# A change to a kernel

A Trainium2 kernel in Tile. Each change is traced through the code before it is run; then its result is given, and at the end why.

## The inputs

From the reference program:

~~~python
D_MODEL = 1024
BATCH = 1
SEQ = 1024
DEPTH = 1
DEC_BATCH = 8
DEC_SEQ = 4
PAST_LEN = 512
PAGE_SIZE = 128
A_HEADS = 8
A_HEAD_DIM = 64
A_WIDTH = A_HEADS * A_HEAD_DIM
Q_BLOCK = 128
B_HEADS = 4
B_HEAD_DIM = 128
B_WIDTH = B_HEADS * B_HEAD_DIM
CONV_W = 4
MLSTM_CHUNK = 64
D_FF = 4 * D_MODEL
N_MOD = 6
RMS_EPS = 1e-6
NEG_INF = -1e30
kernel_name = 'fox_mlstm_hybrid_step'
_drawn_inputs = setup_inputs
def setup_inputs(seed: int = 0) -> dict:
    key = jax.random.key(seed)
    ks = jax.random.split(key, 32)
    f32 = jnp.float32
    n_pages = PAST_LEN // PAGE_SIZE
    n_used = DEC_BATCH * n_pages
    n_phys = n_used + n_used // 4
    n_in = _n_in()
    def nrm(k, shape, s):
        return jax.random.normal(k, shape, f32) * s
    page_table = jax.random.permutation(ks[0], n_phys)[:n_used].reshape(DEC_BATCH, n_pages).astype(jnp.int32)
    return {
        'x_prompt': nrm(ks[1], (BATCH, SEQ, D_MODEL), 1.0),
        'x_sample': nrm(ks[2], (DEC_BATCH, DEC_SEQ, D_MODEL), 1.0),
        'cache_k': nrm(ks[3], (DEPTH, n_phys, PAGE_SIZE, A_HEADS, A_HEAD_DIM), 1.0),
        'cache_v': nrm(ks[4], (DEPTH, n_phys, PAGE_SIZE, A_HEADS, A_HEAD_DIM), 1.0),
        'cache_logf': jax.nn.log_sigmoid(2.0 + nrm(ks[5], (DEPTH, n_phys, PAGE_SIZE, A_HEADS), 1.0)),
        'page_table': page_table,
        'state_C': nrm(ks[6], (DEPTH, DEC_BATCH, B_HEADS, B_HEAD_DIM, B_HEAD_DIM), 0.3),
        'state_n': nrm(ks[7], (DEPTH, DEC_BATCH, B_HEADS, B_HEAD_DIM), 0.3),
        'state_m': nrm(ks[8], (DEPTH, DEC_BATCH, B_HEADS), 1.0),
        'state_conv': nrm(ks[9], (DEPTH, DEC_BATCH, CONV_W - 1, 2 * B_WIDTH), 1.0),
        'c_prompt': nrm(ks[10], (BATCH, D_MODEL), 1.0),
        'c_sample': nrm(ks[11], (DEC_BATCH, D_MODEL), 1.0),
        'w_ada': nrm(ks[12], (DEPTH, D_MODEL, N_MOD * D_MODEL), 0.5 * D_MODEL ** -0.5),
        'b_ada': nrm(ks[13], (DEPTH, N_MOD * D_MODEL), 0.02),
        'g_pre_mix': 1.0 + nrm(ks[14], (DEPTH, D_MODEL), 0.02),
        'g_post_mix': 1.0 + nrm(ks[15], (DEPTH, D_MODEL), 0.02),
        'g_pre_mlp': 1.0 + nrm(ks[16], (DEPTH, D_MODEL), 0.02),
        'g_post_mlp': 1.0 + nrm(ks[17], (DEPTH, D_MODEL), 0.02),
        'w_in': nrm(ks[18], (DEPTH, D_MODEL, n_in), D_MODEL ** -0.5),
        'b_fox_f': 2.0 + nrm(ks[19], (DEPTH, A_HEADS), 0.5),
        'b_ml_i': nrm(ks[20], (DEPTH, B_HEADS), 0.1),
        'b_ml_f': jnp.linspace(3.0, 6.0, B_HEADS, dtype=f32)[None, :] + nrm(ks[21], (DEPTH, B_HEADS), 0.1),
        'conv_w': nrm(ks[22], (DEPTH, CONV_W, 2 * B_WIDTH), CONV_W ** -0.5),
        'conv_b': nrm(ks[23], (DEPTH, 2 * B_WIDTH), 0.02),
        'w_proj_a': nrm(ks[24], (DEPTH, A_WIDTH, D_MODEL), A_WIDTH ** -0.5),
        'w_proj_b': nrm(ks[25], (DEPTH, B_WIDTH, D_MODEL), B_WIDTH ** -0.5),
        'w_out': nrm(ks[26], (DEPTH, D_MODEL, D_MODEL), D_MODEL ** -0.5),
        'w_up': nrm(ks[27], (DEPTH, D_MODEL, D_FF), D_MODEL ** -0.5),
        'w_down': nrm(ks[28], (DEPTH, D_FF, D_MODEL), D_FF ** -0.5),
    }
def setup_inputs(seed=0):
    import zlib
    import numpy as np
    out = dict(_drawn_inputs(seed))
    spreads = {}
    factors = {'cache_logf': 2.725, 'g_post_mix': 22.652, 'g_pre_mlp': 96.44, 'g_post_mlp': 114.016}
    for name, (base, spread) in spreads.items():
        noise = np.random.default_rng([zlib.crc32(name.encode()), seed]).standard_normal(out[name].shape)
        drawn = base * np.exp(spread * noise) if base else spread * noise
        out[name] = __import__('jax').numpy.asarray(drawn.astype(out[name].dtype))
    for name, factor in factors.items():
        out[name] = (out[name] * factor).astype(out[name].dtype)
    return out
~~~

## The kernel

This version passes the check below. Parts that the changes do not touch are left out, as marked.

~~~python
from contextlib import ExitStack, contextmanager, nullcontext
import concourse.bass as bass
import concourse.tile as tile
from concourse import mybir
from concourse.masks import make_identity
from concourse._compat import with_exitstack
F32 = mybir.dt.float32
F32R = mybir.dt.float32r
BF16 = mybir.dt.bfloat16
I32 = mybir.dt.int32
U32 = mybir.dt.uint32
AF = mybir.ActivationFunctionType
ALU = mybir.AluOpType
PSUM = bass.MemoryType.PSUM
DRAM = bass.MemoryType.DRAM
P = 128
D = 1024
NP = 1024
NB = 8
TD = 4
ND = NB * TD
T = NP + ND
CH = ((0, 352), (352, 704), (704, 1056))
TQ = 264
CQ = tuple((a, a + TQ) for a in range(0, T, TQ))
PRE = 4
NPC = 6
NW = 3
TCARGS = {"schedule_with_timeline_sim": True}
X_AT = (0, 1, 1, 1, 0, 0, 0, 6)
GW = 7
EV = ((1, 3),) * 3
CMF = (0,)
RP = (1, 3, 5, 7)
HAT = {5: (0,)}
HO = ((0, 0), (1, 0), (0, 1), (1, 1), (0, 2), (1, 2))
AW = 2
AH, AD = 8, 64
BH, BD = 4, 128
PAST = 512
PAGES = 4
KEYS = PAST + ND
FF = 4096
EPS = 1e-6
NEG = -1e30
KSC = BD ** -0.5
SIG_ORDER = [16, 17, 18, 19] + list(range(16))
G1 = ((0, 1), (1, 2), (2, 3), (3, 4))
ORD = (("u", (0, 1), ((0, 3), (3, 4))), ("d", (0, 1), ()), ("u", (2,), G1), ("d", (2,), ()))
MD = (3, 2)
DH = 2
PRI = {'fd2': 1500, 'fb1': -200, 'fb2': 200, 'fd0': 800, 'fm1': 50, 'mg1': 100, 'fa3': 50, 'mdec': -100, 'mg0': -100, 'md0': 200, 'fd1': -500, 'fa1': 1500, 'ff': 200, 'fdz': 800, 'h00': -200, 'h11': -200, 'h21': 400, 'dx': 50, 'nx': -500}
DH0 = 1
FILL = {'b1': 'sss', 'a0': 'aaa', 'b2': 's', 'a1': '', 'b3': 'ss', 'a2': '', 'a3': 'sssassa', 'dz': 's', 'd0': 's', 'd1': 's', 'd2': '', 'd3': 'a', 'm0': 's', 'm1': 's', 'm2': 'aa', 'm3': 'asaaasaaasaaasaaasaaasaaasaaasaaasaaasaaasaaasaaasaaasaaasaaasaaasaaasaaasaaasaa', 'end': 'sasasasasasasasasasasasasasasasasasasasa'}
def _mark(nc, label):
    pass
@with_exitstack
def hybrid_kernel(ctx: ExitStack, tc: tile.TileContext, ins, outs):
    nc = tc.nc
    pe, act, dve, pool, sp = nc.tensor, nc.scalar, nc.vector, nc.gpsimd, nc.sync
    uid = [0]
    def tl(pl, shape, dt=F32, tag=None, bufs=None):
        uid[0] += 1
        tag = tag or f"u{uid[0]}"
        kw = {} if bufs is None else {"bufs": bufs}
        return pl.tile(list(shape), dt, name=f"{tag}_{uid[0]}", tag=tag, **kw)
    @contextmanager
    def prio(name):
        off = PRI.get(name, 0)
        tc.cur_priority += off
        yield
        tc.cur_priority -= off
    def P_(name, fn, *args):
        with prio(name):
            return fn(*args)
    def f(ap):
        return ap.bitcast(F32)
    def bc(ap, n):
        return ap.broadcast_to(list(ap.shape[:-1]) + [n])
    def tok_tiles(a, b):
        return [(t0, min(t0 + P, b)) for t0 in range(a, b, P)]
    def dram_rows(pr, sm_, t0, t1):
        m = min(max(t0, NP), t1)
        out = [(0, m - t0, pr[t0:m])] if t0 < NP else []
        if t1 > NP:
            out.append((m - t0, t1 - t0, sm_[m - NP:t1 - NP]))
        return out
    x_p = ins["x_prompt"].rearrange("a s d -> (a s) d")
# ... lines 89 to 95 left out
    w_pb = ins["w_proj_b"].rearrange("l k c -> (l k) c")
    w_out = ins["w_out"].rearrange("l k c -> (l k) c")
    w_up = ins["w_up"].rearrange("l k c -> (l k) c")
    w_dn = ins["w_down"].rearrange("l k c -> (l k) c")
# ... lines 100 to 115 left out
    cst = ctx.enter_context(tc.tile_pool(name="cst", bufs=1))
    dr = ctx.enter_context(tc.tile_pool(name="dr", bufs=1, space=DRAM))
    ps = ctx.enter_context(tc.tile_pool(name="ps", bufs=1, space=PSUM))
    work = ExitStack()
    wp = work.enter_context(tc.tile_pool(name="wp", bufs=2))
    fp_ = work.enter_context(tc.tile_pool(name="fp", bufs=1))
    hps = ExitStack()
    hp = hps.enter_context(tc.tile_pool(name="hp", bufs=1, side="right"))
    big = work.enter_context(tc.tile_pool(name="big", bufs=1))
    def slot(role, shape, dt=F32):
        uid[0] += 1
        n, w = {"Pt": (3, KEYS * 2), "PT": (2, T)}.get(role, (1, T))
        t = big.tile([P, w], dt, name=f"{role}_{uid[0]}", tag=role, bufs=n)
# ... lines 129 to 131 left out
        t = t[:shape[0], 0:m]
        if len(shape) == 3:
            t = t.rearrange("p (a b) -> p a b", b=shape[2])
        elif len(shape) == 4:
            t = t.rearrange("p (a b c) -> p a b c", b=shape[2], c=shape[3])
        return t
    PSB = {"g": 3, "s": 2, "t": 2, "o": 1}
    def bank(tag):
        return tl(ps, [P, 512], F32, "ps_" + tag, PSB[tag])
# ... lines 141 to 145 left out
    def load_x(i):
        xt = slot(("QA", "QB", "KA", "KB", "VA", "VB", "vT", "Pt", "Pt")[i], [P, D])
        for r0, r1, src in dram_rows(x_p, x_s, *ttl[i]):
            sp.dma_start(xt[r0:r1], src)
        return xt
    def ada_piece(i):
        return 1 - i // 2 % 2, i // 4, i % 2
    def load_ada(i):
        s_, q, kh = ada_piece(i)
# ... lines 155 to 160 left out
        wr = []
# ... lines 162 to 214 left out
    def split_w(shape, src, fil=False):
        nb = NW
        wr = tl(wp, shape, F32, "wr", nb)
        sp.dma_start(wr, src)
        wh = tl(wp, shape, F32R, "wh", nb)
        wl = tl(wp, shape, F32R, "wl", nb)
        lo_turn[0] += 1
        act.copy(wh, wr)
        (dve if lo_turn[0] % 2 else pool).tensor_sub(wl, wr, f(wh))
        return wh, wl
    def ada_finish(s, k0, n, msb, mod, pt):
        ptv = pt.rearrange("p (a b) -> p a b", b=9)
        for k in range(n):
            pe.matmul(ptv[:, k], msb[:, k * P:(k + 1) * P], sum4, start=True, stop=True)
        dve.tensor_tensor(mod[:, k0:k0 + n], ptv, bc(b_ada_c[:, s * 8 + k0:s * 8 + k0 + n].unsqueeze(2), 9), ALU.add)
# ... lines 230 to 232 left out
    def gain(mod, g, plus):
        dve.scalar_tensor_tensor(mod, mod, plus, bc(g.unsqueeze(2), 9), ALU.add, ALU.mult)
    def ada_first(i):
        s_, q, kh = ada_piece(i)
        wr = ada_w[i]
# ... lines 238 to 250 left out
    def norm_x(i):
        n = ttl[i][1] - ttl[i][0]
        xt = x_l[i]
        sq = slot("stg", [P, D])
        ss = tl(cst, [P, 1], F32, "xss", 3)
        act.activation(sq[:n], xt[:n], AF.Square, accum_out=ss[:n])
        vv = tl(cst, [P, 1], F32, "xvv", 3)
        dve.tensor_scalar(vv[:n], ss[:n], 1.0 / D, EPS, ALU.mult, ALU.add)
        rr = tl(cst, [P, 1], F32, "xrr", 3)
        pool.tensor_tensor(rr[:n], vv[:n], mhalf[:n], ALU.pow)
        dve.tensor_scalar(xt[:n], xt[:n], rr[:n], None, ALU.mult)
        xts.append(xt)
    H = []
# ... lines 264 to 291 left out
    def load_params():
        prow = slot("stg", [120, P])
        act.dma_start(prow[0:48], ins["b_ada"].rearrange("l (r p) -> (l r) p", p=P))
        for i, nm in enumerate(("g_pre_mix", "g_post_mix", "g_pre_mlp", "g_post_mlp")):
            act.dma_start(prow[48 + 8 * i:56 + 8 * i], ins[nm].rearrange("l (r p) -> (l r) p", p=P))
        act.dma_start(prow[80:112], ins["conv_w"].rearrange("l j (r p) -> (l j r) p", p=P))
        act.dma_start(prow[112:120], ins["conv_b"].rearrange("l (r p) -> (l r) p", p=P))
        pt = bank("t")
        pe.transpose(pt[:, :120], prow, ident[:120, :120])
        dve.tensor_copy(prm, pt[:, :120])
# ... lines 302 to 306 left out
        wr = tl(wp, [P, 8, 72], F32, "wr", NW)
# ... lines 308 to 310 left out
        wh = tl(wp, [P, 8, 72], F32R, "wh", NW)
        wl = tl(wp, [P, 8, 72], F32R, "wl", NW)
# ... lines 313 to 322 left out
        for _ in range(X_AT[i]):
# ... lines 324 to 332 left out
    for q, ci in HO:
        while len(xts) < min(9, 3 * ci + 3):
            P_("nx", norm_x, len(xts))
        if (ci, q) not in h_done:
            P_(f"h{ci}{q}", h_part, ci, q)
    def gemm(w, nk, rh, rl, evac, M=P, chunks=CH, bk="g", hook=None):
        wh, wl = w
        for a, b in chunks:
            acc = bank(bk)
            o = acc[:M, :b - a]
            for k in range(nk):
                pe.matmul(o, wh[:, k], rh(k, a, b), start=(k == 0), stop=False)
                pe.matmul(o, wh[:, k], rl(k, a, b), start=False, stop=False)
                last = pe.matmul(o, wl[:, k], rh(k, a, b), start=False, stop=(k == nk - 1))
                if hook:
                    hook(last.ins)
            evac(a, b, o)
    def parts(X):
        return (lambda k, a, b: X[a // 352][0][:, k, :b - a]), (lambda k, a, b: X[a // 352][1][:, k, :b - a])
    h_h, h_l = parts(H)
    def wcol(w, c0, nk=8, k0=0, n=P, fil=False):
        return split_w([P, nk, n], w[k0 * P:(k0 + nk) * P, c0:c0 + n].rearrange("(k p) c -> p k c", p=P), fil)
    def half(w, i):
        return tuple(x[:, :, i * P:(i + 1) * P] for x in w)
    def gemm_h(c0, evac):
        gemm(wcol(w_in, c0), 8, h_h, h_l, evac)
    op = work.enter_context(tc.tile_pool(name="op", bufs=1))
    oT = tl(op, [P, 4, T], F32, "oT", 1)
    dps = ExitStack()
    dp = dps.enter_context(tc.tile_pool(name="dp", bufs=1, side="right"))
# ... lines 363 to 369 left out
    def gather(dst, src, i, b):
        pool.indirect_dma_start(dst, None, src, bass.IndirectOffsetOnAxis(idx[:, i, b:b + 1], 0))
    _mark(nc, "gates")
    d_sg = tl(dr, [20, P, T], F32, "d_sg")
    def sig_unit(i):
        c0 = 3600 + i * P if i < 16 else 3088 + (i - 16) * P
        def evac(a, b, o):
            sg = tl(fp_, [P, 352], F32, "sgo", 2)
            act.activation(sg, o, AF.Sigmoid)
            sp.dma_start(d_sg[i, :, a:b], sg)
        gemm(wcol(w_in, c0, fil=True), 8, h_h, h_l, evac, bk="g")
    def ada_unit(s, q):
        for q2 in range(2):
            ada_quarter(s, q, q2, bank("g"))
    def ada_quarter(s, q, q2, acc):
        c0 = s * D + q * 512 + q2 * 256
        for kh in range(2):
            wr = tl(wp, [P, 4, 256], F32, "wr", NW)
            sp.dma_start(wr, w_ada[kh * 512:(kh + 1) * 512, c0:c0 + 256].rearrange("(k p) c -> p k c", p=P))
            for k in range(4):
                pe.matmul(acc[32 * k:32 * k + 32, 0:256], cs[:, kh * 4 + k], wr[:, k], start=kh == 0, stop=kh == 1)
        msb = tl(fp_, [P, 352], F32, "sgo", 2)[:, 0:256]
        act.copy(msb, acc[:, 0:256])
        ada_finish(s, 4 * q + 2 * q2, 2, msb, mods[s], acc[:, 256:274])
    sigs = [(sig_unit, i) for i in SIG_ORDER]
    adas = [(ada_unit, s_, q_) for s_ in (2, 3, 4, 5) for q_ in (0, 1)]
    def fill(at):
        for c in FILL[at]:
            lst = sigs if c == "s" else adas
            if lst:
                _mark(nc, "fill")
                u = lst.pop(0)
                with prio("f" + at):
                    u[0](*u[1:])
# ... lines 404 to 409 left out
    if True:
        LF = slot("Pt", [72, T])
        gemm(gate_w, 8, h_h, h_l, lambda a, b, o: act.activation(LF[:, a:b], o, AF.Identity, bias=bias), M=72)
        R = 36
        e = slot("Pt", [R, T])
        u = slot("Pt", [R, T])
        L = slot("nF", [R, T])
# ... lines 417 to 428 left out
        on = bc(one[:R, 0:1], NP)
        F = e[:, 0:NP]
# ... lines 431 to 433 left out
        CS = slot("stg", [72, T])
# ... lines 435 to 458 left out
    def dprep():
# ... lines 460 to 474 left out
        A = slot("PT", [P, T])
# ... lines 476 to 480 left out
        B = slot("PT", [P, T])
        LR = B[:64, 0:PAST + TD]
# ... lines 483 to 494 left out
    def qkv(fp):
# ... lines 496 to 500 left out
        QA = slot("QA", [P, NP], F32R)
        QB = slot("QB", [P, NP], F32R)
        def evac_q(a, b, o):
            e_ = min(b, NP)
            n = e_ - a
            act.activation(QA[0:64, a:e_], o[0:64, :n], AF.Copy, scale=0.125)
            act.activation(QB[64:128, a:e_], o[64:128, :n], AF.Copy, scale=0.125)
            dve.scalar_tensor_tensor(QA[64:128, a:e_], o[0:64, :n], 0.125, f(QA[0:64, a:e_]), ALU.mult, ALU.subtract)
            dve.scalar_tensor_tensor(QB[0:64, a:e_], o[64:128, :n], 0.125, f(QB[64:128, a:e_]), ALU.mult, ALU.subtract)
            if b > NP:
                act.activation(qd_h[:, fp], o[:, n:], AF.Copy, scale=0.125)
                dve.scalar_tensor_tensor(qd_l[:, fp], o[:, n:], 0.125, f(qd_h[:, fp]), ALU.mult, ALU.subtract)
# ... lines 513 to 516 left out
        KL = slot("KL", [P, NP], F32R)
        KA = slot("KA", [P, NP], F32R)
        KB = slot("KB", [P, NP], F32R)
# ... lines 520 to 548 left out
        VA = slot("VA", [P, 8, P], F32R)
        VB = slot("VB", [P, 8, P], F32R)
# ... lines 551 to 557 left out
    for fp in range(4):
        heads = nxt
        KL = heads[2]
        _mark(nc, f"attn{fp}")
        if True:
            for hd in range(2):
                Q, K, V = heads[hd]
# ... lines 565 to 625 left out
    if True:
        HK = KEYS // 2
        def dec_scores(g):
            QB = slot("raw", [P, 1024], F32R)
# ... lines 630 to 640 left out
            for b2 in range(2):
# ... lines 642 to 646 left out
                for ft in range(4):
# ... lines 648 to 650 left out
                    KT = slot("Pt", [P, 2, KEYS], F32R)
# ... lines 652 to 665 left out
        def dec_softmax(g, sA, sB, last):
# ... lines 667 to 682 left out
            PD = slot(("stg", "nF")[g % 2], [P, 5, 2, 64], F32R)
# ... lines 684 to 718 left out
        PD = P_("dx", dec_softmax, 0, *sc)
        with tc.issue_after(sc[2]):
            fill("dz")
        for g in range(4):
# ... lines 723 to 727 left out
            if g < 3:
                PD = P_("dx", dec_softmax, g + 1, *sc)
# ... lines 730 to 733 left out
    def merge_1(hook):
        _mark(nc, "merge")
        m1.extend(slot(r, [P, T]) for r in ("QB", "KA", "KB", "nF", "vT", "stg", "Pt", "Pt"))
# ... lines 737 to 742 left out
        def merge_a(ft):
            sp.dma_start(m1[ft], d_sg[ft])
            def evac(a, b, o):
                dve.tensor_tensor(m1[ft][:, a:b], o, m1[ft][:, a:b], ALU.mult)
            return evac
        for ft in range(8):
# ... lines 749 to 754 left out
    ms = mss.enter_context(tc.tile_pool(name="ms", bufs=1, side="right"))
    hb_ = []
    if True:
# ... lines 758 to 764 left out
        def conv(col0, r, role):
            xc = slot("stg", [P, 3 + NP])
            dve.memset(xc[:, 0:3], 0.0)
            def evac(a, b, o):
                e_ = min(b, NP)
                act.copy(xc[:, 3 + a:3 + e_], o[:, :e_ - a])
                if b > NP:
                    act.copy(xd[:, r, :, 3:3 + TD], o[:, e_ - a:].rearrange("p (b t) -> p b t", t=TD))
# ... lines 773 to 780 left out
        def mg(h):
# ... lines 782 to 784 left out
            vT = slot(roles[2], [P, NP])
            def evac(a, b, o):
                e_ = min(b, NP)
                act.copy(vT[:, a:e_], o[:, :e_ - a])
                if b > NP:
                    act.copy(qkd[:, 2, h], o[:, e_ - a:])
# ... lines 791 to 794 left out
        def mrec(h, qT, kT, vT):
# ... lines 796 to 809 left out
            E = slot("Pt", [P, 8, P])
# ... lines 811 to 840 left out
            C = None
            for c in range(8):
# ... lines 843 to 863 left out
                C = Cn
# ... lines 865 to 944 left out
        def mdec_heads():
            pkb, gw, wsb, nT, decay = (mdv[k] for k in ("pkb", "gw", "wsb", "nT", "decay"))
            for h in range(BH):
# ... lines 948 to 954 left out
                pe.transpose(pt[:ND, P:2 * P], kd, ident)
                pe.matmul(pt[:ND, 256:256 + ND], kd, qd, start=True, stop=True)
                act.copy(Vd[:, 0:P], pt[:ND, 0:P])
                kv = tl(mp, [ND, P + ND], F32, "kv", 2)
                act.copy(kv, pt[:ND, P:256 + ND])
                Ed = tl(mp, [ND, ND], F32, "Ed", 2)
                yield
                dve.scalar_tensor_tensor(Ed, pkb[:ND, 0, h], gw[:, 0, h:h + 1], mask_e, ALU.add, ALU.add)
                act.activation(Ed, Ed, AF.Exp)
# ... lines 964 to 968 left out
                po = bank("o")
                pe.matmul(po[:, 0:ND], Vd[:, 0:P], Ed, start=True, stop=False)
                for b in range(NB):
                    if b % 2 == 0:
                        yield
                    pe.matmul(po[:, b * TD:(b + 1) * TD], Cd[:, b], qsd[:, b * TD:(b + 1) * TD], start=False, stop=(b == NB - 1))
                yield
                pe.matmul(po[:, ND:2 * ND], one[:ND], Ed, start=True, stop=False)
                pe.matmul(po[:, ND:2 * ND], one, qn, start=False, stop=True)
                dd = tl(mp, [P, 2, ND], F32, "dd", 2)
                act.copy(dd[:, 0], po[:, 0:ND])
# ... lines 980 to 985 left out
                for b0 in (0, 3, 6):
                    nb = min(3, NB - b0)
                    yield
                    pm = bank("s")
                    pv = pm[:, 0:3 * (P + 1)].rearrange("p (b e) -> p b e", b=3)
                    for b in range(nb):
                        pe.matmul(pv[:, b], Kd[:, b0 + b], Vd, start=True, stop=True)
                    for b in range(nb):
                        dve.scalar_tensor_tensor(Cd[:, b0 + b], Cd[:, b0 + b], decay[:, b0 + b, h:h + 1], pv[:, b, 0:P], ALU.mult, ALU.add)
                    dve.tensor_tensor(nn_t[:, b0:b0 + nb, h:h + 1], nn_t[:, b0:b0 + nb, h:h + 1], pv[:, 0:nb, P:P + 1], ALU.add)
                sp.dma_start(nC_s[:, h].rearrange("b d e -> d b e"), Cd)
        def mdec_end():
            pt = bank("t")
            pe.transpose(pt[:ND, 0:P], nn_t.rearrange("p b h -> p (b h)"), ident)
            nn_r = tl(mp, [ND, 2, BD], F32, "io", 1)
            dve.tensor_copy(nn_r[:, 0], pt[:ND, 0:P])
            sp.dma_start(nn_s, nn_r[:, 0])
        qkv_h = [P_("mg0", mg, 0), P_("mg1", mg, 1)]
        n_st = 0
        for h in range(BH):
            if h == MD[0]:
                dec_steps = mdec()
            for c in mrec(h, *qkv_h[h]):
                if h >= MD[0] and c % MD[1] == 0 and n_st < 4:
                    _mark(nc, "mdec")
                    P_("md0", next, dec_steps)
                    n_st += 1
                    _mark(nc, f"mrec{h}")
            if h < 2:
                qkv_h.append(P_("mg", mg, h + 2))
            fill(f"m{h}")
        def dec_on(ins):
            turn[0] += 1
            if turn[0] % DH == 0 and turn[0] > DH0:
                _mark(nc, "mdec")
                with prio("mdec"), tc.issue_after(ins):
                    next(dec_steps, None)
                _mark(nc, "merge")
        turn = [0]
# ... lines 1025 to 1027 left out
        for _ in dec_steps:
            pass
        mdec_end()
        for h in range(BH):
# ... lines 1032 to 1036 left out
        sp.dma_start(nn_p, np_r[:BH, 0])
    mss.close()
    hps.close()
    ms2 = ExitStack()
    mgp = ms2.enter_context(tc.tile_pool(name="mg", bufs=1, reuse_waits="tile", side="right"))
    yps = ExitStack()
    yp = yps.enter_context(tc.tile_pool(name="yp", bufs=1, side="right"))
    yl = tl(op, [P, 4, T], F32R, "oT", 1)
    yh = []
    for k in range(4):
        yh.append(slot(("PT", "PT", "Pt", "raw")[k], [P, T], F32R))
        act.copy(yh[k], hb_[k])
        dve.tensor_sub(yl[:, k], hb_[k], f(yh[k]))
    MG = [(tl(mgp, [P, 8, TQ], F32R, "X", 8), tl(mgp, [P, 8, TQ], F32R, "X", 8)) for _ in CQ]
    def merge_b(ft):
        sgs = {}
        for a, b in CQ:
            sgs[a] = tl(yp, [P, TQ], F32, "sg", 6)
            sp.dma_start(sgs[a], d_sg[8 + ft, :, a:b])
        def evac(a, b, o):
            sg = sgs[a]
            dve.tensor_tensor(sg, o, sg, ALU.mult)
            pool.tensor_tensor(sg, m1[ft][:, a:b], sg, ALU.add)
            mh, ml = MG[a // TQ]
            act.copy(mh[:, ft], sg)
            dve.tensor_sub(ml[:, ft], sg, f(mh[:, ft]))
        return evac
    for ft in range(8):
        ev = merge_b(ft)
        if ft % 2 == 0:
            w2 = wcol(w_pb, ft * P, 4, n=2 * P)
        gemm(half(w2, ft % 2), 4, lambda k, a, b: yh[k][:, a:b], lambda k, a, b: yl[:, k, a:b], ev, chunks=CQ)
    yps.close()
    work.close()
    gt_m, sh_f, a_f, gt_f = (mods[i] for i in (2, 3, 4, 5))
    gain(gt_m, g_c["post_mix"], 0.0)
    gain(a_f, g_c["pre_mlp"], 1.0)
    gain(gt_f, g_c["post_mlp"], 0.0)
    w2p = ctx.enter_context(tc.tile_pool(name="w2p", bufs=1, reuse_waits="tile"))
    turn = [0]
    def raw_w(w, k0, nk, c0, n):
        wr = tl(w2p, [P, nk, n], F32, "raw", 3)
        sp.dma_start(wr, w[k0 * P:(k0 + nk) * P, c0:c0 + n].rearrange("(k p) c -> p k c", p=P))
        return wr
    def split4(src):
        h_ = tl(w2p, [P, 4, P], F32R, "ph", NPC)
        l_ = tl(w2p, [P, 4, P], F32R, "pl", NPC)
        act.copy(h_, src)
        turn[0] += 1
        (dve if turn[0] % 3 == 0 else pool).tensor_sub(l_, src, f(h_))
        return h_, l_
    _mark(nc, "wout")
    qps = ExitStack()
    qp = qps.enter_context(tc.tile_pool(name="qp", bufs=1, reuse_waits="tile"))
    nps = ExitStack()
    npl = nps.enter_context(tc.tile_pool(name="np", bufs=1, reuse_waits="tile"))
    d_x1 = tl(dr, [P, 8, T], F32, "d_x1")
    d_u = tl(dr, [FF // P, P, T], F32, "d_u")
    def sums(pl, n):
        w_ = (n + P - 1) // P * P
        t = tl(pl, [P, 640], F32, "ssq", 2)
        pool.memset(t[:, n:w_], 0.0)
        return t
    def rstd(ssq, n):
        nt = (n + P - 1) // P
        pm = bank("o")
        rv = tl(cst, [P, 5], F32, "rv", 2)
        rt = tl(cst, [P, 5], F32, "rt", 2)
        for i in range(nt):
            pe.matmul(pm[:, i:i + 1], ssq[:, i * P:(i + 1) * P], one[:, 0:1], start=True, stop=True)
        dve.tensor_scalar(rv[:, :nt], pm[:, 0:nt], 1.0 / D, EPS, ALU.mult, ALU.add)
        pool.tensor_tensor(rt[:, :nt], rv[:, :nt], bc(mhalf, nt), ALU.pow)
        return rt
    def rstd_bc(pl, ssq, n):
        rt = rstd(ssq, n)
        r = tl(pl, [P, n], F32, "r", 2)
        for c0 in range(0, n, 512):
            c1 = min(c0 + 512, n)
            pr = bank("s")
            for t0 in range(c0, c1, P):
                w_ = min(P, n - t0)
                pe.matmul(pr[:, t0 - c0:t0 - c0 + w_], bc(rt[:w_, t0 // P:t0 // P + 1], P), ident[:w_, :w_], start=True, stop=True)
            act.copy(r[:, c0:c1], pr[:, :c1 - c0])
        return r
    def per_seq(dst, src, v, ft, m, n, op):
        v4 = lambda t_: t_[:, m:n].rearrange("p (b t) -> p b t", t=TD)
        dve.tensor_tensor(v4(dst), v4(src), bc(v[:, ft, 1:9].unsqueeze(2), TD), op)
    def scaled(y, r, gg, ft, m, n):
        dve.scalar_tensor_tensor(y[:, :m], y[:, :m], gg[:, ft, 0:1], r[:, :m], ALU.mult, ALU.mult)
        if m < n:
            dve.tensor_tensor(y[:, m:n], y[:, m:n], r[:, m:n], ALU.mult)
            per_seq(y, y, gg, ft, m, n, ALU.mult)
    def mg_h(k, a, b):
        return MG[a // TQ][0][:, k]
    def mg_l(k, a, b):
        return MG[a // TQ][1][:, k]
    TH = T // 2
    Q = []
    hi, lo = {}, {}
    def xs(pl, dt=F32R):
        return tl(pl, [P, 4, TH], dt, "X", 8 if pl is mgp else 7)
    def part(name, x, hpl, lpl):
        hi[name], lo[name] = xs(hpl), xs(lpl)
        act.copy(hi[name], x)
        dve.tensor_sub(lo[name], x, f(hi[name]))
    for th in range(2):
        a, b = th * TH, (th + 1) * TH
        m = min(b, NP) - a
        Q.append([xs(qp, F32) for _ in range(2)])
        Y = lambda ft: Q[th][ft // 4][:, ft % 4]
        ssq = sums(npl, TH)
        for fp in range(4):
            wr = raw_w(w_out, 0, 8, fp * 2 * P, 2 * P)
            for ft in (2 * fp, 2 * fp + 1):
                pieces = [split4(wr[:, 4 * kh:4 * kh + 4, (ft % 2) * P:(ft % 2 + 1) * P]) for kh in range(2)]
                def evac(a_, b_, o):
                    c = slice(a_ - a, b_ - a)
                    act.copy(Y(ft)[:, c], o)
                    if ft == 0:
                        act.activation(ssq[:, c], o, AF.Square)
                    else:
                        sq = tl(npl, [P, TQ], F32, "sq", 2)
                        act.activation(sq, o, AF.Square)
                        pool.tensor_tensor(ssq[:, c], ssq[:, c], sq, ALU.add)
                for a_, b_ in CQ[2 * th:2 * th + 2]:
                    o = bank("g")[:, :TQ]
                    for k in range(8):
                        (wh, wl), kk = pieces[k // 4], k % 4
                        pe.matmul(o, wh[:, kk], mg_h(k, a_, b_), start=(k == 0), stop=False)
                        pe.matmul(o, wh[:, kk], mg_l(k, a_, b_), start=False, stop=False)
                        pe.matmul(o, wl[:, kk], mg_h(k, a_, b_), start=False, stop=(k == 7))
                    evac(a_, b_, o)
        xT = [xs(mgp if th else qp, F32) for _ in range(2)]
        for t0, t1 in tok_tiles(a, b):
            w_ = t1 - t0
            for q in range(2):
                xt = tl(w2p, [P, 512], F32, "S", 4)
                for r0, r1, src in dram_rows(x_p, x_s, t0, t1):
                    sp.dma_start(xt[r0:r1], src[:, q * 512:(q + 1) * 512])
                pt = bank("t").rearrange("p (a b) -> p a b", b=P)
                for k in range(4):
                    pe.transpose(pt[:, k, :w_], xt[:w_, k * P:(k + 1) * P], ident[:w_, :w_])
                act.copy(xT[q][:, :, t0 - a:t1 - a], pt[:, :, :w_])
        r = rstd_bc(npl, ssq, TH)
        ssq2 = sums(npl, TH)
        for ft in range(8):
            y = Y(ft)
            scaled(y, r, gt_m, ft, m, TH)
            (pool if ft % 2 else dve).tensor_tensor(y, y, xT[ft // 4][:, ft % 4], ALU.add)
            if ft == 0:
                act.activation(ssq2[:, :TH], y, AF.Square)
            else:
                sq = tl(npl, [P, TH], F32, "sq2", 2)
                act.activation(sq, y, AF.Square)
                (dve if ft % 2 else pool).tensor_tensor(ssq2[:, :TH], ssq2[:, :TH], sq, ALU.add)
            if ft % 4 == 3:
                sp.dma_start(d_x1[:, ft - 3:ft + 1, a:b], Q[th][ft // 4])
        r2 = rstd_bc(npl, ssq2, TH)
        for ft in range(8):
            y = Y(ft)
            scaled(y, r2, a_f, ft, m, TH)
            act.activation(y[:, :m], y[:, :m], AF.Identity, bias=sh_f[:, ft, 0:1])
            if m < TH:
                per_seq(y, y, sh_f, ft, m, TH, ALU.add)
        if th == 0:
            for kq in range(2):
                part(kq, Q[0][kq], qp, mgp)
    nps.close()
    _mark(nc, "up")
    def operands():
        (B11, B21), (B12, B22) = Q
        t3 = xs(qp, F32)
        pool.tensor_tensor(t3, B22, B12, ALU.subtract)
        dve.tensor_tensor(B12, B12, B11, ALU.subtract)
        dve.tensor_tensor(B11, B22, B12, ALU.subtract)
        dve.tensor_tensor(B21, B21, B11, ALU.subtract)
        part("T2", B11, mgp, mgp)
        part("T1", B12, mgp, mgp)
        part("T4", B21, mgp, mgp)
        part("T3", t3, qp, qp)
        part("B22", B22, qp, qp)
    stg = ExitStack()
    sgp = stg.enter_context(tc.tile_pool(name="sgp", bufs=1, reuse_waits="tile"))
    bank_n = [0]
    def bank8():
        bank_n[0] += 1
        return bank("gggsstto"[bank_n[0] % 8])
    SUB = ((0, TQ), (TQ, TH))
    def product(accs_, w, x, first):
        wh, wl = w
        for (s0, s1), acc in zip(SUB, accs_):
            o = acc[:, :TQ]
            for k in range(4):
                pe.matmul(o, wh[:, k], hi[x][:, k, s0:s1], start=first and k == 0, stop=False, skip_group_check=True)
                pe.matmul(o, wh[:, k], lo[x][:, k, s0:s1], start=False, stop=False, skip_group_check=True)
                pe.matmul(o, wl[:, k], hi[x][:, k, s0:s1], start=False, stop=k == 3, skip_group_check=True)
    def u_out(c, ft, th):
        act.activation(c, c, AF.Relu)
        act.activation(c, c, AF.Square)
        sp.dma_start(d_u[ft, :, th * TH:(th + 1) * TH], c)
    def first_two(i):
        wr = raw_w(w_up, 0, 8, 2 * i * P, P)
        A11, A12 = split4(wr[:, 0:4]), split4(wr[:, 4:8])
        ab, bb = [bank8() for _ in SUB], [bank8() for _ in SUB]
        s = tl(sgp, [P, TH], F32, "s", PRE)
        c11 = tl(sgp, [P, TH], F32, "c", 3)
        product(ab, A11, 0, True)
        for (s0, s1), acc in zip(SUB, ab):
            act.copy(s[:, s0:s1], acc[:, :TQ])
        product(bb, A12, 1, True)
        for (s0, s1), acc in zip(SUB, bb):
            dve.tensor_tensor(c11[:, s0:s1], acc[:, :TQ], s[:, s0:s1], ALU.add)
        u_out(c11, 2 * i, 0)
        return s
    def pair(i, s=None):
        wr = raw_w(w_up, 0, 8, 2 * i * P, 2 * P)
        a11, a12, a21, a22 = wr[:, 0:4, 0:P], wr[:, 4:8, 0:P], wr[:, 0:4, P:], wr[:, 4:8, P:]
        S = [tl(w2p, [P, 4, P], F32, "S", 4) for _ in range(4)]
        dve.tensor_tensor(S[0], a21, a22, ALU.add)
        dve.tensor_tensor(S[1], S[0], a11, ALU.subtract)
        dve.tensor_tensor(S[2], a11, a21, ALU.subtract)
        dve.tensor_tensor(S[3], a12, S[1], ALU.subtract)
        ab = [bank8() for _ in SUB]
        tiles = {}
        def read(what):
            for n_, ((s0, s1), acc) in enumerate(zip(SUB, ab)):
                t = tl(sgp, [P, TQ], F32, "v", 4)
                tiles[what, n_] = t
                if pre:
                    dve.tensor_tensor(t, acc[:, :TQ], s[:, s0:s1], ALU.add)
                else:
                    act.copy(t, acc[:, :TQ])
        def add(c, what, bb):
            for n_, ((s0, s1), acc) in enumerate(zip(SUB, bb)):
                dve.tensor_tensor(c[:, s0:s1], acc[:, :TQ], tiles[what, n_], ALU.add)
        quad = lambda: tl(sgp, [P, TH], F32, "c", 3)
        pre = s is not None
        if not pre:
            product(ab, split4(a11), 0, True)
            read("M1")
            bb = [bank8() for _ in SUB]
            product(bb, split4(a12), 1, True)
            c11 = quad()
            add(c11, "M1", bb)
            u_out(c11, 2 * i, 0)
        product(ab, split4(S[1]), "T2", pre)
        read("U2")
        db = [bank8() for _ in SUB]
        product(db, split4(S[0]), "T1", True)
        product(ab, split4(S[2]), "T3", False)
        read("U3")
        c22 = quad()
        add(c22, "U3", db)
        u_out(c22, 2 * i + 1, 1)
        product(ab, split4(a22), "T4", False)
        c21 = quad()
        for (s0, s1), acc in zip(SUB, ab):
            if pre:
                dve.tensor_tensor(c21[:, s0:s1], acc[:, :TQ], s[:, s0:s1], ALU.add)
            else:
                act.copy(c21[:, s0:s1], acc[:, :TQ])
        u_out(c21, 2 * i + 1, 0)
        product(db, split4(S[3]), "B22", False)
        c12 = quad()
        add(c12, "U2", db)
        u_out(c12, 2 * i, 1)
    kept = [first_two(i) for i in range(PRE)]
    operands()
    for i in range(FF // (2 * P)):
        pair(i, kept[i] if i < PRE else None)
    stg.close()
    qps.close()
    ms2.close()
    _mark(nc, "down")
    FC = 4
    NJ = FF // (FC * P)
    dnp = ctx.enter_context(tc.tile_pool(name="dnp", bufs=1, reuse_waits="tile"))
    xw = ctx.enter_context(tc.tile_pool(name="xw", bufs=1, reuse_waits="tile", side="right"))
    def trio(tag):
        t = [tl(dnp, [P, T], F32, tag, 8).rearrange("p (a b) -> p a b", b=352) for _ in range(3)]
        return lambda ft: t[ft // 3][:, ft % 3]
    def load_u(j):
        out = []
        for i in range(FC):
            lt = tl(dnp, [P, T], F32R, "ul", 8)
            ht = tl(dnp, [P, T], F32R, "uh", 8)
            sp.dma_start(f(lt), d_u[j * FC + i])
            act.copy(ht, f(lt))
            (dve if i % 2 else pool).tensor_sub(lt, f(lt), f(ht))
            out.append((ht, lt))
        return (lambda k, a, b: out[k][0][:, a:b]), (lambda k, a, b: out[k][1][:, a:b])
    acc_t = [tl(xw, [P, 8, 352], F32, f"acc{c}", 1) for c in range(3)]
    accs = [lambda ft, c=c: acc_t[c][:, ft] for c in range(3)]
    wd = []
    for j in range(NJ):
        u_h, u_l = load_u(j)
        def down_evac(ft):
            def evac(a, b, o):
                if j == 0:
                    act.copy(accs[a // 352](ft), o)
                else:
                    dve.tensor_tensor(accs[a // 352](ft), accs[a // 352](ft), o, ALU.add)
            return evac
        for q in range(2):
            wr = raw_w(w_dn, j * FC, FC, q * 512, 512)
            for c in range(4):
                if j < NJ - 1:
                    gemm(split4(wr[:, :, c * P:(c + 1) * P]), FC, u_h, u_l, down_evac(4 * q + c))
                else:
                    d_h = tl(xw, [P, FC, P], F32R, f"dh{4 * q + c}", 1)
                    d_l = tl(xw, [P, FC, P], F32R, f"dl{4 * q + c}", 1)
                    act.copy(d_h, wr[:, :, c * P:(c + 1) * P])
                    dve.tensor_sub(d_l, wr[:, :, c * P:(c + 1) * P], f(d_h))
                    wd.append((d_h, d_l))
    def load_x1(a, b):
        t = [tl(dnp, [P, T], F32, "uh", 8).rearrange("p (a b) -> p a b", b=352) for _ in range(3)]
        for i, n_ in enumerate((3, 3, 2)):
            sp.dma_start(t[i][:, 0:n_], d_x1[:, 3 * i:3 * i + n_, a:b])
        return lambda ft: t[ft // 3][:, ft % 3]
    def residual(a, b):
        x1 = load_x1(a, b)
        yts = []
        for t0, t1 in tok_tiles(a, b):
            yt = tl(dnp, [P, T], F32, "ul", 8)[:, :D]
            for q in range(2):
                pt = bank("s")
                for k in range(4):
                    pe.transpose(pt[:t1 - t0, k * P:(k + 1) * P], x1(q * 4 + k)[:, t0 - a:t1 - a], ident)
                act.copy(yt[:t1 - t0, q * 512:(q + 1) * 512], pt[:t1 - t0])
            yts.append(yt)
        return yts
    def down_last(a, b):
        n = b - a
        m = min(b, NP) - a
        acc = accs[a // 352]
        ssq = sums(xw, n)
        for ft in range(8):
            def evac(a_, b_, o):
                dve.tensor_tensor(acc(ft), acc(ft), o, ALU.add)
                sq = tl(xw, [P, 352], F32, "sq2", 2) if ft else ssq[:, :352]
                act.activation(sq, acc(ft), AF.Square)
                if ft:
                    (dve if ft == 7 else pool).tensor_tensor(ssq[:, :352], ssq[:, :352], sq, ALU.add)
                dve.tensor_scalar(acc(ft)[:, :m], acc(ft)[:, :m], gt_f[:, ft, 0:1], None, ALU.mult)
                if b > NP:
                    per_seq(acc(ft), acc(ft), gt_f, ft, m, n, ALU.mult)
            gemm(wd[ft], FC, u_h, u_l, evac, chunks=((a, b),))
        return ssq
    def finish(a, b, yts, ssq):
        acc = accs[a // 352]
        rt = rstd(ssq, b - a)
        for i, (t0, t1) in enumerate(tok_tiles(a, b)):
            w_ = t1 - t0
            yt = yts[i]
            for q in range(2):
                pt = bank("g" if b == T and i else "t")
                for k in range(4):
                    pe.transpose(pt[:w_, k * P:(k + 1) * P], acc(q * 4 + k)[:, t0 - a:t1 - a], ident)
                yq = yt[:w_, q * 512:(q + 1) * 512]
                dve.scalar_tensor_tensor(yq, pt[:w_], rt[:w_, i:i + 1], yq, ALU.mult, ALU.add)
            for r0, r1, dst in dram_rows(y_p, y_s, t0, t1):
                sp.dma_start(dst, yt[r0:r1])
    def finish_cm(a, b, ssq):
        n = b - a
        acc = accs[a // 352]
        x1 = load_x1(a, b)
        r = rstd_bc(xw, ssq, n)
        for ft in range(8):
            dve.tensor_tensor(acc(ft), acc(ft), r, ALU.mult)
            (pool if ft in RP else dve).tensor_tensor(acc(ft), acc(ft), x1(ft), ALU.add)
        for t0, t1 in tok_tiles(a, b):
            w_ = t1 - t0
            yt = tl(dnp, [P, T], F32, "ul", 8)[:, :D]
# ... lines 1410 to 1414 left out
            for r0, r1, dst in dram_rows(y_p, y_s, t0, t1):
                sp.dma_start(dst, yt[r0:r1])
    yts = None if 0 in CMF else residual(*CH[0])
    for c, (a, b) in enumerate(CH):
        ssq = down_last(a, b)
        y_ = yts
        if c < 2 and c + 1 not in CMF:
            yts = residual(*CH[c + 1])
        if c in CMF:
            P_("ff", finish_cm, a, b, ssq)
        else:
            finish(a, b, y_, ssq)
_INS = [
    "x_prompt", "x_sample", "cache_k", "cache_v", "cache_logf", "page_table", "state_C", "state_n", "state_m",
    "state_conv", "c_prompt", "c_sample", "w_ada", "b_ada", "g_pre_mix", "g_post_mix", "g_pre_mlp", "g_post_mlp",
    "w_in", "b_fox_f", "b_ml_i", "b_ml_f", "conv_w", "conv_b", "w_proj_a", "w_proj_b", "w_out", "w_up", "w_down",
]
_OUTS = [
# ... lines 1433 to 1437 left out
def kernel(**inputs):
# ... lines 1439 to 1442 left out
    arrays, ins = {}, {}
    for name in _INS:
        a = np.ascontiguousarray(inputs[name])
        arrays[f"in_{name}"] = a
        ins[name] = nc.dram_tensor(f"in_{name}", a.shape, mybir.dt.from_np(a.dtype), kind="ExternalInput").ap()
    outs = [nc.dram_tensor(f"out_{i}", s, F32, kind="ExternalOutput").ap() for i, s in enumerate(_OUTS)]
    with tile.TileContext(nc, **TCARGS) as tc:
        hybrid_kernel(tc, ins, outs)
    r = run_bass_kernel_spmd(nc, [arrays], core_ids=[0])
    return tuple(r.results[0][f"out_{i}"] for i in range(len(_OUTS)))
~~~

## The check

Each version is built for the chip and then run in the instruction-level simulator with its race detector on. The run must end, and the outputs must be finite and agree with the reference within bounds. A version can fail by a data race, a semaphore race, a deadlock, NaN or inf, wrong values, a read of memory that it has not written, or a refusal by the build. The simulator fills memory that was never written with NaN and refuses most reads of bytes that still belong to an earlier tile. Tile gives a tile its slot at its first write; tiles of one tag take their slots in the order in which the code first writes them, while other ready work may be reordered; a deadlock over slots is found when the kernel is built.

## Change 1, to the kernel above

~~~diff
--- before.py
+++ after.py
@@ -23,7 +23,11 @@
 CH = ((0, 352), (352, 704), (704, 1056))
 TQ = 264
 CQ = tuple((a, a + TQ) for a in range(0, T, TQ))
-PRE = 4
+PRE = 6
+TH = T // 2
+NORM_AT = ((0, 0), (0, 1), (2, 1), (3, 1), (4, 0), (4, 1))
+XT_AT = (3, 4, 5, 6, 7)
+NORM2_AT = (0, 1, 4, 5, 6, 7)
 NPC = 6
 NW = 3
 TCARGS = {"schedule_with_timeline_sim": True}
@@ -1075,7 +1079,7 @@
     w2p = ctx.enter_context(tc.tile_pool(name="w2p", bufs=1, reuse_waits="tile"))
     turn = [0]
     def raw_w(w, k0, nk, c0, n):
-        wr = tl(w2p, [P, nk, n], F32, "raw", 3)
+        wr = tl(w2p, [P, nk, n], F32, "raw", 2)
         sp.dma_start(wr, w[k0 * P:(k0 + nk) * P, c0:c0 + n].rearrange("(k p) c -> p k c", p=P))
         return wr
     def split4(src):
@@ -1091,6 +1095,7 @@
     nps = ExitStack()
     npl = nps.enter_context(tc.tile_pool(name="np", bufs=1, reuse_waits="tile"))
     d_x1 = tl(dr, [P, 8, T], F32, "d_x1")
+    d_s = tl(dr, [PRE, P, TH], F32, "d_s")
     d_u = tl(dr, [FF // P, P, T], F32, "d_u")
     def sums(pl, n):
         w_ = (n + P - 1) // P * P
@@ -1107,9 +1112,8 @@
         dve.tensor_scalar(rv[:, :nt], pm[:, 0:nt], 1.0 / D, EPS, ALU.mult, ALU.add)
         pool.tensor_tensor(rt[:, :nt], rv[:, :nt], bc(mhalf, nt), ALU.pow)
         return rt
-    def rstd_bc(pl, ssq, n):
-        rt = rstd(ssq, n)
-        r = tl(pl, [P, n], F32, "r", 2)
+    def rstd_bc(pl, rt, n):
+        r = tl(pl, [P, TH], F32, "n", 8 if pl is npl else 1)[:, :n]
         for c0 in range(0, n, 512):
             c1 = min(c0 + 512, n)
             pr = bank("s")
@@ -1130,7 +1134,6 @@
         return MG[a // TQ][0][:, k]
     def mg_l(k, a, b):
         return MG[a // TQ][1][:, k]
-    TH = T // 2
     Q = []
     hi, lo = {}, {}
     def xs(pl, dt=F32R):
@@ -1139,34 +1142,13 @@
         hi[name], lo[name] = xs(hpl), xs(lpl)
         act.copy(hi[name], x)
         dve.tensor_sub(lo[name], x, f(hi[name]))
-    for th in range(2):
+    def after(ins):
+        return tc.issue_after(ins) if ins is not None else nullcontext()
+    Y = lambda th, ft: Q[th][ft // 4][:, ft % 4]
+    ssqs = {}
+    def turn_x(th):
         a, b = th * TH, (th + 1) * TH
-        m = min(b, NP) - a
-        Q.append([xs(qp, F32) for _ in range(2)])
-        Y = lambda ft: Q[th][ft // 4][:, ft % 4]
-        ssq = sums(npl, TH)
-        for fp in range(4):
-            wr = raw_w(w_out, 0, 8, fp * 2 * P, 2 * P)
-            for ft in (2 * fp, 2 * fp + 1):
-                pieces = [split4(wr[:, 4 * kh:4 * kh + 4, (ft % 2) * P:(ft % 2 + 1) * P]) for kh in range(2)]
-                def evac(a_, b_, o):
-                    c = slice(a_ - a, b_ - a)
-                    act.copy(Y(ft)[:, c], o)
-                    if ft == 0:
-                        act.activation(ssq[:, c], o, AF.Square)
-                    else:
-                        sq = tl(npl, [P, TQ], F32, "sq", 2)
-                        act.activation(sq, o, AF.Square)
-                        pool.tensor_tensor(ssq[:, c], ssq[:, c], sq, ALU.add)
-                for a_, b_ in CQ[2 * th:2 * th + 2]:
-                    o = bank("g")[:, :TQ]
-                    for k in range(8):
-                        (wh, wl), kk = pieces[k // 4], k % 4
-                        pe.matmul(o, wh[:, kk], mg_h(k, a_, b_), start=(k == 0), stop=False)
-                        pe.matmul(o, wh[:, kk], mg_l(k, a_, b_), start=False, stop=False)
-                        pe.matmul(o, wl[:, kk], mg_h(k, a_, b_), start=False, stop=(k == 7))
-                    evac(a_, b_, o)
-        xT = [xs(mgp if th else qp, F32) for _ in range(2)]
+        xT = xTs[th]
         for t0, t1 in tok_tiles(a, b):
             w_ = t1 - t0
             for q in range(2):
@@ -1177,31 +1159,79 @@
                 for k in range(4):
                     pe.transpose(pt[:, k, :w_], xt[:w_, k * P:(k + 1) * P], ident[:w_, :w_])
                 act.copy(xT[q][:, :, t0 - a:t1 - a], pt[:, :, :w_])
-        r = rstd_bc(npl, ssq, TH)
+            yield
+    def norms(th):
+        a, b = th * TH, (th + 1) * TH
+        m = min(b, NP) - a
+        xT = xTs[th]
+        rt = rstd(ssqs[th], TH)
+        yield
+        r = rstd_bc(npl, rt, TH)
         ssq2 = sums(npl, TH)
         for ft in range(8):
-            y = Y(ft)
+            y = Y(th, ft)
             scaled(y, r, gt_m, ft, m, TH)
             (pool if ft % 2 else dve).tensor_tensor(y, y, xT[ft // 4][:, ft % 4], ALU.add)
             if ft == 0:
                 act.activation(ssq2[:, :TH], y, AF.Square)
             else:
-                sq = tl(npl, [P, TH], F32, "sq2", 2)
+                sq = tl(npl, [P, TH], F32, "n", 8)
                 act.activation(sq, y, AF.Square)
                 (dve if ft % 2 else pool).tensor_tensor(ssq2[:, :TH], ssq2[:, :TH], sq, ALU.add)
             if ft % 4 == 3:
                 sp.dma_start(d_x1[:, ft - 3:ft + 1, a:b], Q[th][ft // 4])
-        r2 = rstd_bc(npl, ssq2, TH)
+        yield
+        rt = rstd(ssq2, TH)
+        yield
+        r2 = rstd_bc(npl, rt, TH)
         for ft in range(8):
-            y = Y(ft)
+            y = Y(th, ft)
             scaled(y, r2, a_f, ft, m, TH)
             act.activation(y[:, :m], y[:, :m], AF.Identity, bias=sh_f[:, ft, 0:1])
             if m < TH:
                 per_seq(y, y, sh_f, ft, m, TH, ALU.add)
-        if th == 0:
-            for kq in range(2):
-                part(kq, Q[0][kq], qp, mgp)
-    nps.close()
+            if th == 0 and ft % 4 == 3:
+                part(ft // 4, Q[0][ft // 4], qp, mgp)
+        yield
+    xTs, turns = {}, {}
+    chain = iter(())
+    for th in range(2):
+        a = th * TH
+        Q.append([xs(qp, F32) for _ in range(2)])
+        ssq = ssqs[th] = sums(npl, TH)
+        for fp in range(4):
+            wr = raw_w(w_out, 0, 8, fp * 2 * P, 2 * P)
+            for ft in (2 * fp, 2 * fp + 1):
+                pieces = [split4(wr[:, 4 * kh:4 * kh + 4, (ft % 2) * P:(ft % 2 + 1) * P]) for kh in range(2)]
+                for si, (a_, b_) in enumerate(CQ[2 * th:2 * th + 2]):
+                    o = bank("g")[:, :TQ]
+                    for k in range(8):
+                        (wh, wl), kk = pieces[k // 4], k % 4
+                        pe.matmul(o, wh[:, kk], mg_h(k, a_, b_), start=(k == 0), stop=False)
+                        pe.matmul(o, wh[:, kk], mg_l(k, a_, b_), start=False, stop=False)
+                        last = pe.matmul(o, wl[:, kk], mg_h(k, a_, b_), start=False, stop=(k == 7))
+                    c = slice(a_ - a, b_ - a)
+                    y = Y(th, ft)[:, c]
+                    dve.tensor_copy(y, o)
+                    if ft == 0:
+                        act.activation(ssq[:, c], y, AF.Square)
+                    else:
+                        sq = tl(npl, [P, TQ], F32, "v", 4)
+                        act.activation(sq, y, AF.Square)
+                        pool.tensor_tensor(ssq[:, c], ssq[:, c], sq, ALU.add)
+                    with after(last.ins):
+                        if (ft, si) in NORM_AT:
+                            next(chain, None)
+                        if si and ft in XT_AT:
+                            if th not in turns:
+                                xTs[th] = [xs(mgp if th else qp, F32) for _ in range(2)]
+                                turns[th] = turn_x(th)
+                            next(turns[th], None)
+        for _ in chain:
+            pass
+        for _ in turns[th]:
+            pass
+        chain = norms(th)
     _mark(nc, "up")
     def operands():
         (B11, B21), (B12, B22) = Q
@@ -1215,8 +1245,6 @@
         part("T4", B21, mgp, mgp)
         part("T3", t3, qp, qp)
         part("B22", B22, qp, qp)
-    stg = ExitStack()
-    sgp = stg.enter_context(tc.tile_pool(name="sgp", bufs=1, reuse_waits="tile"))
     bank_n = [0]
     def bank8():
         bank_n[0] += 1
@@ -1229,26 +1257,29 @@
             for k in range(4):
                 pe.matmul(o, wh[:, k], hi[x][:, k, s0:s1], start=first and k == 0, stop=False, skip_group_check=True)
                 pe.matmul(o, wh[:, k], lo[x][:, k, s0:s1], start=False, stop=False, skip_group_check=True)
-                pe.matmul(o, wl[:, k], hi[x][:, k, s0:s1], start=False, stop=k == 3, skip_group_check=True)
+                last = pe.matmul(o, wl[:, k], hi[x][:, k, s0:s1], start=False, stop=k == 3, skip_group_check=True)
+        return last.ins
     def u_out(c, ft, th):
         act.activation(c, c, AF.Relu)
         act.activation(c, c, AF.Square)
         sp.dma_start(d_u[ft, :, th * TH:(th + 1) * TH], c)
-    def first_two(i):
+    def first_two(i, n_):
         wr = raw_w(w_up, 0, 8, 2 * i * P, P)
         A11, A12 = split4(wr[:, 0:4]), split4(wr[:, 4:8])
         ab, bb = [bank8() for _ in SUB], [bank8() for _ in SUB]
-        s = tl(sgp, [P, TH], F32, "s", PRE)
-        c11 = tl(sgp, [P, TH], F32, "c", 3)
-        product(ab, A11, 0, True)
+        s = tl(npl, [P, TH], F32, "n", 8)
+        c11 = tl(npl, [P, TH], F32, "n", 8)
+        last = product(ab, A11, 0, True)
+        step(last, 2 * n_)
         for (s0, s1), acc in zip(SUB, ab):
             act.copy(s[:, s0:s1], acc[:, :TQ])
-        product(bb, A12, 1, True)
+        last = product(bb, A12, 1, True)
+        step(last, 2 * n_ + 1)
         for (s0, s1), acc in zip(SUB, bb):
             dve.tensor_tensor(c11[:, s0:s1], acc[:, :TQ], s[:, s0:s1], ALU.add)
         u_out(c11, 2 * i, 0)
-        return s
-    def pair(i, s=None):
+        sp.dma_start(d_s[n_], s)
+    def pair(i, pre):
         wr = raw_w(w_up, 0, 8, 2 * i * P, 2 * P)
         a11, a12, a21, a22 = wr[:, 0:4, 0:P], wr[:, 4:8, 0:P], wr[:, 0:4, P:], wr[:, 4:8, P:]
         S = [tl(w2p, [P, 4, P], F32, "S", 4) for _ in range(4)]
@@ -1258,9 +1289,12 @@
         dve.tensor_tensor(S[3], a12, S[1], ALU.subtract)
         ab = [bank8() for _ in SUB]
         tiles = {}
+        if pre:
+            s = tl(npl, [P, TH], F32, "n", 8)
+            sp.dma_start(s, d_s[i])
         def read(what):
             for n_, ((s0, s1), acc) in enumerate(zip(SUB, ab)):
-                t = tl(sgp, [P, TQ], F32, "v", 4)
+                t = tl(npl, [P, TQ], F32, "v", 4)
                 tiles[what, n_] = t
                 if pre:
                     dve.tensor_tensor(t, acc[:, :TQ], s[:, s0:s1], ALU.add)
@@ -1269,8 +1303,7 @@
         def add(c, what, bb):
             for n_, ((s0, s1), acc) in enumerate(zip(SUB, bb)):
                 dve.tensor_tensor(c[:, s0:s1], acc[:, :TQ], tiles[what, n_], ALU.add)
-        quad = lambda: tl(sgp, [P, TH], F32, "c", 3)
-        pre = s is not None
+        quad = lambda: tl(npl, [P, TH], F32, "n", 8)
         if not pre:
             product(ab, split4(a11), 0, True)
             read("M1")
@@ -1300,11 +1333,18 @@
         c12 = quad()
         add(c12, "U2", db)
         u_out(c12, 2 * i, 1)
-    kept = [first_two(i) for i in range(PRE)]
+    def step(last, at):
+        if at in NORM2_AT:
+            with after(last):
+                next(chain, None)
+    for i in range(PRE):
+        first_two(i, i)
+    for _ in chain:
+        pass
     operands()
     for i in range(FF // (2 * P)):
-        pair(i, kept[i] if i < PRE else None)
-    stg.close()
+        pair(i, i < PRE)
+    nps.close()
     qps.close()
     ms2.close()
     _mark(nc, "down")
@@ -1400,7 +1440,7 @@
         n = b - a
         acc = accs[a // 352]
         x1 = load_x1(a, b)
-        r = rstd_bc(xw, ssq, n)
+        r = rstd_bc(xw, rstd(ssq, n), n)
         for ft in range(8):
             dve.tensor_tensor(acc(ft), acc(ft), r, ALU.mult)
             (pool if ft in RP else dve).tensor_tensor(acc(ft), acc(ft), x1(ft), ALU.add)
~~~

### Trace

1. Hunks in order.
- Constants: `PRE` 4→6, `TH`=528 made global, plus `NORM_AT`, `XT_AT`, `NORM2_AT`.
- `raw_w`: tag "raw" 3→2 slots.
- New DRAM tile `d_s` [6,128,528].
- `rstd_bc` takes `rt`; `r` moves to tag "n" (8 slots in `npl`, 1 in `xw`), sliced `[:, :n]`.
- The w_out loop splits into generators `turn_x` and `norms`, stepped inside the matmul loop under `issue_after`; evacuation becomes `dve.tensor_copy`; `sq` moves to "v" (4); `part` moves inside the last ft loop.
- `sgp` removed; `s`, `c11`, `quad`, `t` move to `npl` ("n", "v").
- `first_two` steps `chain` through `step` and stores `s` to `d_s`; `pair` reloads it.
- `nps.close()` moves after the pairs; `finish_cm` uses the new signature.

2. Schedule. At th=0 `chain` is empty; `turn_x(0)` has 5 token tiles (528 = 4·128+16) and 5 steps at ft 3..7, si=1. At th=1, `norms(0)` steps: (0,0) `rstd`; (0,1) `rstd_bc`, residual, `ssq2`; (2,1) `rstd(ssq2)`; (3,1) `r2` and parts 0, 1; (4,0) ends it. At (3,1) `next(chain)` precedes `xTs[1]`. `norms(1)` starts at `step` 0, after `ssqs[1]` and `xTs[1]` exist, and its segments run at 0, 1, 4, 5. `step` is defined before the first `first_two` call. All names are written before being read.

3. Tag "ssq", 2 slots. Tiles: ssqs[0], ssqs[1], ssq2 of th0, ssq2 of th1. The third needs the release of ssqs[0], last read by `rstd` at (0,0), ahead of its memset at (0,1). The fourth needs ssqs[1], read at step 0, memset at step 1. Both releases come earlier in code order. `rv`/`rt` (2 slots): each `rt` is consumed one segment later, before the next-but-one `rstd`.

4. Tag "X" in `qp`, 7 slots: Q0a, Q0b, xT0a, xT0b, Q1a, Q1b make six. hi[0] takes the seventh; hi[1] needs an xT0 tile, whose last readers are the residual adds at (0,1). Then `t3` takes the other xT0 slot; hi/lo T3 and B22 take the Q slots freed by the T1, T2, T4 parts and `t3`, in the old allocation order. Closed by the residual segment preceding (3,1).

5. Tag "X" in `mgp`, 8 slots, all filled by MG[0..3] (hi, lo). MG[0], MG[1] are last read by th=0 matmuls and free four slots. lo[0], lo[1], xT1a, xT1b need exactly four. MG[2], MG[3] stay live until ft=7 of th=1, and T2/T1/T4 (six tiles) come afterwards, taking those four plus the two xT1 slots freed at step 1. The count fits with nothing to spare. First writes follow code order: lo[0], lo[1], then `xT[0]`, `xT[1]` in `turn_x(1)`.

6. Tag "n", 8 slots. th0: r, seven `sq`, then r2 needs one release; r and every `sq` are finished in segment 2. In `first_two(0)`: `s` and `c11` are created before `step`, but `s` is first written after step 0; step 1 writes r and seven `sq` before `c11` is first written. Live at once: `s`, r, and short-lived `sq` tiles each released by its add. The seventh `sq` needs the first `sq` released, which depends only on DVE/Pool adds. `c11` then follows. In `pair`: `s`, c22, c21, c12 (or c11) at most; well within 8. Creation order differs from write order, but slots go by first write.

7. PSUM slots, where creation order now also differs from write order. `bank8` indexes "gggsstto" with `bank_n % 8` starting at 1. `first_two(0)`: ab = g,g; bb = s,s. Step 0: `rstd` takes "o" (1 slot, free). Step 1 comes after `product(bb…)` and before the DVE adds that read bb. It calls `rstd_bc` with n=528: two `bank("s")` tiles (0..512, 512..528). `PSB["s"]` = 2, and both slots are held by bb, already written by the matmuls.

8. Does that close a cycle? bb is released after `dve.tensor_tensor(c11[:, s0:s1], acc[:, :TQ], s…)`. That add is the first write of `c11`, tag "n". Tiles of one tag are first written in code order. In code order, `r` (first written by `act.copy(r[:, c0:c1], pr…)`) and the seven `sq` tiles of step 1 are written before `c11`. So: `c11` first write waits on r's first write; r's first write reads `pr`; `pr` needs an "s" slot; both "s" slots are released only after the `c11` adds (bb[0] by the add into columns 0..264, which is the first write; bb[1] by the second add). The second add, into columns 264..528, is also a write of `c11`; whichever executes first gives `c11` its slot and must respect the tag order, so neither can go ahead of r. No earlier "s" tile offers relief: two slots, two bb tiles, both written ahead of `pr` in code order. The cycle is closed on every schedule.

9. Check of the bank arithmetic. `bank_n` starts at 0 and increments first: ab gets indices 1, 2 → 'g','g'; bb gets 3, 4 → 's','s'. `bank8` is not called before `first_two(0)`. `NORM2_AT` holds 0 and 1; step 0 runs up to the first `yield` (only `rstd`), step 1 runs `rstd_bc`. `chain` is `norms(1)`, unstarted at that point. The count holds.

10. A second instance. `first_two(1)`: indices 5, 6, 7, 0 → t,t,o,g; steps 2, 3 are absent from `NORM2_AT`, so no clash with "o". `first_two(2)`: indices 1..4 again → g,g,s,s. Step 4 `rstd` on "o"; step 5 `rstd_bc` wants "s" while bb holds both, and r2 ("n") precedes `c11`. The same cycle, met later.

11. Remaining places. "raw" at 2 slots: each `wr` is read by splits that precede the next-but-one load in code order. "v" at 4: `pair` holds U2 (2 tiles) and U3 (2 tiles), M1 being released by `add(c11…)` first. `d_s[n_]` is written for 0..5 and read for i<6, ordered through the DRAM tile. `dve.tensor_copy` from PSUM to fp32 SBUF is legal. In `finish_cm`, `r` is [128,352] after slicing, matching `acc(ft)`; part of the rest of `finish_cm` is left out. Space: `npl` per partition is ssq 5120 + n 16896 + v 4224 = 26240 bytes, against 15680 before, while "raw" drops 8192; later `sgp` (19008) is gone. The total cannot be formed from the printed lines.

12. Weighing. Steps 3–6 and 11 close; space stays unsummed with net growth near 2.4 KiB. The fault certain on every schedule is the slot cycle in `first_two(0)` at step 1: `pr` waits for an "s" bank, the banks wait for the first write of `c11`, and that waits behind r in tag "n". The build is expected to report this deadlock.

Verdict before the run: it deadlocks (chance of passing: 22 in 100).

### Result

The version deadlocked.

~~~text
DeadlockException: Deadlock detected!
Tile ps_s_2154_11867 (needed by I-11868, InstMatmult from kernel.py::1122) is waiting for a slot of tag 'ps_s' of pool 'ps' (bufs=2); all of that tag's slots are held by ps_s_2146_11802, ps_s_2147_11803.
Tile raw_2263_12567 (needed by I-12568, InstDMACopy from kernel.py::1083) is waiting for a slot of tag 'raw' of pool 'w2p' (bufs=2); all of that tag's slots are held by raw_2214_12288, raw_2236_12385.
Tile ps_t_2197_12154 (needed by I-12160, InstMatmult from kernel.py::1258) is waiting for a slot of tag 'ps_t' of pool 'ps' (bufs=2); all of that tag's slots are held by ps_t_2169_11950, ps_t_2170_11951.
Tile ps_g_2200_12157 (needed by I-12198, InstMatmult from kernel.py::1258) is waiting for a slot of tag 'ps_g' of pool 'ps' (bufs=3); all of that tag's slots are held by ps_g_2172_11953, ps_g_2180_12022, ps_g_2181_12023.
Tile ph_2217_12294 (needed by I-12296, InstTensorCopy from kernel.py::1088) is waiting for a slot of tag 'ph' of pool 'w2p' (bufs=6); all of that tag's slots are held by ph_2178_12018, ph_2193_12146, ph_2195_12150, ph_2204_12218, ph_2206_12222, ph_2215_12290.
If the tiles on a line above must be live at the same time, raise bufs= for their tag or give some of them another tag.
  line 1489, in kernel: with tile.TileContext(nc, **TCARGS) as tc:
~~~

## Trying a fix

Steps 7 and 8 found it: `ps_s_2154_11867` at line 1122 is `pr`, and `ps_s_2146_11802` and `ps_s_2147_11803` are `bb`. The other lines follow. Moving `step(last, 2 * n_ + 1)` behind the reads of `bb` mends call 5 too.

~~~diff
--- before.py
+++ after.py
@@ -1275,9 +1275,9 @@
             act.copy(s[:, s0:s1], acc[:, :TQ])
         last = product(bb, A12, 1, True)
-        step(last, 2 * n_ + 1)
         for (s0, s1), acc in zip(SUB, bb):
             dve.tensor_tensor(c11[:, s0:s1], acc[:, :TQ], s[:, s0:s1], ALU.add)
         u_out(c11, 2 * i, 0)
         sp.dma_start(d_s[n_], s)
+        step(last, 2 * n_ + 1)
     def pair(i, pre):
         wr = raw_w(w_up, 0, 8, 2 * i * P, 2 * P)
~~~

Every release that `pr`, `r` and the `sq` tiles need now comes earlier in code order, at calls 1 and 5 alike. The PE instructions still follow `last`. Calls 0 and 4 need only the bank `o`, already free for them. No tile is added; the up phase holds 960 bytes per partition less than before change 1. The remaining risk is a second fault, in the tight `X` slots or behind an omitted line, that the deadlock hid. Chance of passing: 87 in 100.

The patched version passed the check.

The patched version passed, which confirms the cycle and that no second deadlock lay behind it; it was not run on a chip. The patch cures the fault for the check. It gives up only a position: segments two and four of `norms(1)` now follow the adds into `c11` in code order, still behind `last` on TensorE. A tag of its own for `c11` would break the cycle too, at a cost in space; no run tested that.

## Why change 1 failed

The check's own rule decides the case: tiles of one tag are first written in code order. A tile written between a product and the reads that release its banks must therefore not do both of two things: wait, itself or through a tile it is written from, for one of those banks, with no other slot of that tag to be had; and come ahead, in its own tag, of the tile that the reads write.

The earlier kernel drew the same s, s banks. It was protected because all four `rstd_bc` calls of the two halves preceded `first_two` in code, and `c11` had tag "c"; either alone was enough.

On a chip. The build stops while the instructions are being ordered, so no program exists and nothing reaches a chip.

The trace in hindsight. Step 8 decided it, on the bank indices of steps 7 and 9, which recount correctly. Step 12's "net growth near 2.4 KiB" (26240 − 15680 − 8192 = 2368 bytes, which is 2.3 KiB) holds only for the w_out phase. In the up phase the old layout had `sgp` at 19008 with `npl` closed, so the footprint falls by 960 bytes. The second instance in step 10, `first_two(2)` at step 5, is mended by the same moved line: the patched version still draws "s" there, but the adds that release it now come first. The pass settles the unsummed space doubt and the tight X counts of steps 4 and 5 for the check. Step 3's claim that the fourth "ssq" tile needs the release of `ssqs[1]` is too strong: the third tile is last read at (2,1), so its slot is already free, and the count closes either way. Step 4 counts `Q1b` as placed before `hi[0]`, but its first write is the copy at ft 4 of the second half, after the parts at (3,1). At (3,1) only five tiles of the `qp` tag "X" have been written, so `hi[0]` and `hi[1]` need no release, and it is `Q1b` that needs the slot of an `xT0` tile. Both `xT0` tiles are last read at (0,1), so the count still closes.

To carry over. When a generator is stepped between a product's matmuls and the reads that evacuate it, list the PSUM tags the inserted segment allocates against the banks held at that point. Then check whether the evacuating write shares a tag with a tile the segment writes first.
